# A change to a kernel

A Trainium2 kernel in raw Bass. Each change is traced through the code before it is run; then its result is given, and at the end why.

## The inputs

From the reference program:

~~~python
D_MODEL = 1024
BATCH = 1
SEQ = 512
DEPTH = 2
HEAD_DIM = 64
Q_BLOCK = 128
ROPE_THETA = 10000.0
NORM_EPS = 1e-6
A_HEADS = 4
A_V_DIM = 2 * HEAD_DIM
B_HEADS = 8
B_PATTERNS = ((128, 1), (512, 4), (2048, 16))
C_HEADS = 4
C_NOPE_DIM = 64
C_ROPE_DIM = 32
C_V_DIM = 128
C_Q_RANK = 384
C_KV_RANK = 256
D_HEADS = 4
D_HEAD_DIM = 128
MIX_WIDTH = A_HEADS * A_V_DIM + B_HEADS * HEAD_DIM
EVEN_WIDTHS = (A_HEADS * 2 * HEAD_DIM, A_HEADS * 2 * HEAD_DIM, A_HEADS * A_V_DIM,
               B_HEADS * HEAD_DIM, B_HEADS * HEAD_DIM, B_HEADS * HEAD_DIM)
ODD_WIDTHS = (C_Q_RANK, C_KV_RANK, C_ROPE_DIM,
              D_HEADS * D_HEAD_DIM, D_HEADS * D_HEAD_DIM, D_HEADS * D_HEAD_DIM)
EVEN_IN = 3072
ODD_IN = 2208
D_FF = 2816
CONV_WIDTH = 3
N_EVEN = (DEPTH + 1) // 2
N_ODD = DEPTH // 2
kernel_name = "hybrid_diff_dilated_mla_stickbreak_trunk"
_drawn_inputs = setup_inputs
def setup_inputs(seed: int = 0) -> dict:
    key = jax.random.key(seed)
    ks = iter(jax.random.split(key, 32))
    def dense(shape, fan_in):
        return jax.random.normal(next(ks), shape, jnp.float32) * (fan_in ** -0.5)
    def gain(shape):
        return 1.0 + 0.02 * jax.random.normal(next(ks), shape, jnp.float32)
    def small(shape, std):
        return std * jax.random.normal(next(ks), shape, jnp.float32)
    return {
        "x": jax.random.normal(next(ks), (BATCH, SEQ, D_MODEL), jnp.float32),
        "mix_norm_g": gain((DEPTH, D_MODEL)),
        "ffn_norm_g": gain((DEPTH, D_MODEL)),
        "final_norm_g": gain((D_MODEL,)),
        "ab_w_in": dense((N_EVEN, D_MODEL, EVEN_IN), D_MODEL),
        "a_lambda_q1": small((N_EVEN, HEAD_DIM), 0.1),
        "a_lambda_k1": small((N_EVEN, HEAD_DIM), 0.1),
        "a_lambda_q2": small((N_EVEN, HEAD_DIM), 0.1),
        "a_lambda_k2": small((N_EVEN, HEAD_DIM), 0.1),
        "a_subln_g": gain((N_EVEN, A_V_DIM)),
        "ab_w_out": dense((N_EVEN, MIX_WIDTH, D_MODEL), MIX_WIDTH),
        "cd_w_in": dense((N_ODD, D_MODEL, ODD_IN), D_MODEL),
        "c_q_norm_g": gain((N_ODD, C_Q_RANK)),
        "c_w_uq": dense((N_ODD, C_Q_RANK, C_HEADS * (C_NOPE_DIM + C_ROPE_DIM)), C_Q_RANK),
        "c_kv_norm_g": gain((N_ODD, C_KV_RANK)),
        "c_w_ukv": dense((N_ODD, C_KV_RANK, C_HEADS * (C_NOPE_DIM + C_V_DIM)), C_KV_RANK),
        "cd_w_out": dense((N_ODD, MIX_WIDTH, D_MODEL), MIX_WIDTH),
        "ffn_w_up": dense((DEPTH, D_MODEL, 2 * D_FF), D_MODEL),
        "ffn_conv_w": dense((DEPTH, CONV_WIDTH, D_FF), CONV_WIDTH),
        "ffn_conv_b": small((DEPTH, D_FF), 0.01),
        "ffn_w_down": dense((DEPTH, D_FF, D_MODEL), D_FF),
    }
def setup_inputs(seed=0):
    import zlib
    import numpy as np
    out = dict(_drawn_inputs(seed))
    spreads = {}
    factors = {'ffn_norm_g': 2.963,
     'final_norm_g': 2.995,
     'a_lambda_q1': 8.0,
     'a_subln_g': 4.072,
     'c_q_norm_g': 8.0,
     'c_kv_norm_g': 8.0,
     'ffn_conv_b': 8.0}
    for name, (base, spread) in spreads.items():
        noise = np.random.default_rng([zlib.crc32(name.encode()), seed]).standard_normal(out[name].shape)
        drawn = base * np.exp(spread * noise) if base else spread * noise
        out[name] = __import__('jax').numpy.asarray(drawn.astype(out[name].dtype))
    for name, factor in factors.items():
        out[name] = (out[name] * factor).astype(out[name].dtype)
    return out
~~~

## The kernel

This version passes the check below. Parts that the changes do not touch are left out, as marked.

~~~python
import math
from contextlib import ExitStack
import concourse.bass as bass
from concourse import mybir
SEQ, DM, DFF = 512, 1024, 2816
NT = SEQ // 128
KT = DM // 128
FT = DFF // 128
UNIT = 2048
LO_COLS = 512
IN_COLS = 4 * 384
EPS = 1e-6
# ... lines 13 to 20 left out
W_C = W_D23 + 2
W_UQ = W_C + 3
W_UKV = W_UQ + 1
W_OUT1 = W_UKV + 1
W_UP1 = W_OUT1 + 4
# ... lines 26 to 30 left out
def trunk_program(nc, x_in, weights, consts, masks, vectors, gains, out):
# ... lines 32 to 35 left out
    with ExitStack() as ctx:
# ... lines 37 to 103 left out
        q_split, k_high, k_low = (nc.alloc_sbuf_tensor_at(n, [128, 2, SEQ], f32r, offset=split_at + 4 * 2 * SEQ * j)
                                  for j, n in enumerate(("q_split", "k_high", "k_low")))
# ... lines 106 to 110 left out
        w_hi_ready, w_lo_ready, mm_done = sem("w_hi_ready"), sem("w_lo_ready"), sem("mm_done")
# ... lines 112 to 130 left out
        d_k, latent_sum, dv_copied, c_copied, c_squared, c_turned, c_hi, c_lo, q_scaled, kv_scaled, c_roped = (
            sem(n) for n in ("d_k", "latent_sum", "dv_copied", "c_copied", "c_squared", "c_turned", "c_hi", "c_lo",
# ... lines 133 to 138 left out
        block = ctx.enter_context(nc.Block())
        class Own:
            def __init__(self, eng, steps):
                self.eng, self.steps, self.n, self.shift = eng, steps, 0, 0
            def mark(self, ins):
                ins.then_inc(self.steps, 1)
                self.n += 1
                return self.n
            def wait(self, value):
                self.eng.wait_ge(self.steps, self.shift + value)
            def link(self, ins):
                self.wait(self.mark(ins))
            def loop(self, i, turns, marks):
                start, self.shift = self.n, i * marks
                def end():
                    assert self.n - start == marks, self.n - start
                    self.n, self.shift = start + turns * marks, 0
                return end
        def load_x(eng, t):
            eng.dma_start(x[:, t, :], x_in[0, t * 128:(t + 1) * 128, :]).then_inc(x_loaded[t], 16)
        def norm_base(k):
            return 4 * (k - 1)
        def unit(k):
            return k // 2, k % 2, 128 * (k // 2 + 1)
        X_STEPS, A_FREE, B_FREE = (4, 5, 7, 8), 6, 8
        FIRST_BANK = (6, 7, 2, 3)
        FIRST_TURN = (0, 2, 4, 0)
        BOTH = (0, 1)
        D_PROJECT = {0: (0, 5), 1: (5, 10), 2: (10, 15), 3: (15, 20), 4: (20, 24), 5: (24, 28), 6: (28, 32)}
        D_FILL = {7: (("q", 0, (0,)),), 8: (("q", 1, (0,)),), 9: (("q", 0, (1,)), ("q", 1, (1,))), 10: (("q", 2, BOTH),),
                  11: (("q", 3, BOTH),), 12: (("kv", 0, (0,)), ("kv", 1, (0,))), 13: (("kv", 0, (1,)), ("kv", 1, (1,))),
                  14: (("kv", 2, BOTH),), 15: (("kv", 3, BOTH),)}
        C_BANK = (0, 1, 4, 5, 2)
        UQ_BANK = (0, 1, 4, 5)
        UKV_BANK = (2, 6, 0, 4)
        O_BANK = (2, 3, 0, 1)
        def latents_ending(n):
            return [(kind, t) for kind, t, parts in D_FILL.get(n, ()) if 1 in parts]
        def d_unit(n):
            p, (i, m, w) = n // 8, unit(n % 8)
            return (p, i, m, w) if p == 0 else (p, 3 - i, m, 128 * (4 - i))
# ... lines 180 to 186 stand in the diff
        OUT_FILL = {0: 1, 2: 2, 3: 3, 4: 4, 5: 5, 7: 6}
        OUT_ADD = {0: 0, 1: 1, 3: 2, 4: 3, 5: 4, 6: 5, 8: 6}
        @block.sync
        def _(sp):
            def load(m, slot, used=UNIT):
                sp.dma_start(w_raw[:, slot, 0:used], weights[m, :, 0:used]).then_inc(w_loaded[slot], 16)
            sp.dma_start(cst[:, 0:C_CMUL], consts[:, 0:C_CMUL]).then_inc(ident_loaded, 16)
            sp.dma_start(w_raw[:, 0, 0:768], weights[0, :, 0:768]).then_inc(first_loaded, 16)
            sp.dma_start(w_raw[:, 0, 768:IN_COLS], weights[0, :, 768:IN_COLS]).then_inc(w_loaded[0], 16)
            load_x(sp, 1)
            load_x(sp, 2)
            load(1, 1, IN_COLS)
            load_x(sp, 3)
            sp.dma_start(cst[:, C_CMUL:], consts[:, C_CMUL:]).then_inc(cst_loaded, 16)
            sp.dma_start(vec[:, :], vectors).then_inc(vec_loaded, 16)
            sp.dma_start(masks_f32, masks).then_inc(mask_loaded, 16)
            with sp.Fori(1, n_tiles // 2) as j:
                for slot in range(2):
                    sp.wait_ge(w_lo_ready, 2 * j + slot - 1)
                    sp.dma_start(w_raw[:, slot, :].unsqueeze(1),
                                 weights[ds(2 * j + slot, 1), :, :].rearrange("m p n -> p m n"))\
                      .then_inc(w_loaded[slot], 16)
            if n_tiles % 2:
                sp.wait_ge(w_lo_ready, n_tiles - 2)
                load(n_tiles - 1, (n_tiles - 1) % 2)
            for t in range(NT):
                sp.wait_ge(front_scaled, t + 1)
                sp.wait_ge(src_ready, 4 * NT + t + 1)
                sp.dma_start(out[0, t * 128:(t + 1) * 128, :], final[:, t, :]).then_inc(out_stored, 16)
            sp.wait_ge(out_stored, 16 * NT)
        @block.gpsimd
        def _(pool):
            own = Own(pool, pool_own)
            def split_lo(m, slot, used=UNIT, step=LO_COLS):
                pool.wait_ge(w_hi_ready, m + 1)
                for c in range(0, used, step):
                    cols = slice(c, c + step)
                    ins = pool.tensor_tensor(w_lo[:, slot, cols], w_raw[:, slot, cols],
                                             w_hi[:, slot, cols].bitcast(f32), ALU.subtract)
                ins.then_inc(w_lo_ready, 1)
            def split_range(a, b):
                b = min(b, n_tiles)
                if a >= b:
                    return
                if a % 2:
                    split_lo(a, 1)
                    a += 1
                if b - a >= 2:
                    with pool.Fori(0, (b - a) // 2) as j:
                        for slot in range(2):
                            split_lo(2 * j + (a + slot), slot)
                if (b - a) % 2:
                    split_lo(b - 1, 0)
            def rope_tile(g, t):
                pool.wait_ge(part_sum, 4 * g + (t + 1))
                src = y[:, t, ds(384 * g, 256)].rearrange("p (m d) -> p m d", m=4)
                t1, t2 = (tmp[:, j, 256 * (t % 2):256 * (t % 2) + 256].rearrange("p (m d) -> p m d", m=4) for j in range(2))
                cos, sin = (tab[:, t, :].unsqueeze(1).broadcast_to([128, 4, 64]) for tab in (cos64, sin64))
                own.mark(pool.tensor_tensor(t1, src, cos, ALU.mult))
                own.mark(pool.tensor_tensor(t2[:, :, 0:32], src[:, :, 32:64], sin[:, :, 0:32], ALU.mult))
                own.link(pool.tensor_tensor(t2[:, :, 32:64], src[:, :, 0:32], sin[:, :, 32:64], ALU.mult))
                q_dst, k_dst = stage_q(t), stage_k(t)
                pool.tensor_tensor(q_dst, t1[:, 0:2, :], t2[:, 0:2, :], ALU.add).then_inc(rope_ready, 1)
                k1, k2 = (tt[:, 2:4, :].unsqueeze(2).broadcast_to([128, 2, 2, 64]) for tt in (t1, t2))
                pool.tensor_tensor(k_dst, k1, k2, ALU.add).then_inc(rope_ready, 1)
            pool.wait_ge(cst_loaded, 16)
            for t in range(2):
                rope_tile(0, t)
            with pool.Fori(1, 8) as g:
                end = own.loop(g - 1, 7, 12)
                pool.wait_ge(qk_turned, 3 * g)
                for t in range(NT):
                    pool.wait_ge(rope_ready, 8 * g + 2 * t - 2)
                    rope_tile(g, t)
                end()
# ... lines 262 to 268 stand in the diff
            t1 = c_tmp[:, 0, 0:128].rearrange("p (t d) -> p t d", t=NT).unsqueeze(2)
            t2 = c_tmp[:, 1, 0:128].rearrange("p (t d) -> p t d", t=NT).unsqueeze(2)
            c4, s4 = cos32.unsqueeze(2), sin32.unsqueeze(2)
            own.mark(pool.tensor_tensor(t1, kr4, c4, ALU.mult))
            own.mark(pool.tensor_tensor(t2[:, :, :, 0:16], kr4[:, :, :, 16:], s4[:, :, :, 0:16], ALU.mult))
            own.link(pool.tensor_tensor(t2[:, :, :, 16:], kr4[:, :, :, 0:16], s4[:, :, :, 16:], ALU.mult))
            own.link(pool.tensor_tensor(kr4, t1, t2, ALU.add))
            k4 = k_tok.rearrange("p t (h d) -> p t h d", h=4)
            pool.tensor_copy(k4[:, :, :, 64:96], kr4.broadcast_to([128, NT, 4, 32])).then_inc(c_roped, 1)
            for t in range(NT):
                pool.wait_ge(q_scaled, t + 1)
                q4 = q_tok[:, t, :].rearrange("p (h d) -> p h d", h=4)[:, :, 64:96]
                t1, t2 = (c_tmp[:, j, 128 * t:128 * t + 128].rearrange("p (h d) -> p h d", h=4) for j in range(2))
                c4, s4 = (tab[:, t, :].unsqueeze(1).broadcast_to([128, 4, 32]) for tab in (cos32, sin32))
                own.mark(pool.tensor_tensor(t1, q4, c4, ALU.mult))
                own.mark(pool.tensor_tensor(t2[:, :, 0:16], q4[:, :, 16:], s4[:, :, 0:16], ALU.mult))
                own.link(pool.tensor_tensor(t2[:, :, 16:], q4[:, :, 0:16], s4[:, :, 16:], ALU.mult))
                ins = pool.tensor_tensor(q4, t1, t2, ALU.add)
            ins.then_inc(c_roped, 1)
            split_range(W_OUT1, n_tiles)
        @block.scalar
        def _(sc):
            own = Own(sc, act_own)
            def split_hi(slot, fill, used=UNIT):
                sc.wait_ge(w_loaded[slot], 16 * fill)
                sc.activation(w_hi[:, slot, 0:used], w_raw[:, slot, 0:used], ACT.Copy).then_inc(w_hi_ready, 1)
            def split_piece(m, a, b, last):
                sc.wait_ge(w_loaded[m % 2], 16 * (m // 2 + 1))
                ins = sc.activation(w_hi[:, m % 2, a:b], w_raw[:, m % 2, a:b], ACT.Copy)
                if last:
                    ins.then_inc(w_hi_ready, 1)
            def split_after(n):
                if n + 2 < n_tiles:
                    sc.wait_ge(mm_done, 4 * (n + 1))
                    split_hi(n % 2, n // 2 + 2)
            def split_after_in_loop(i, n0):
                sc.wait_ge(mm_done, 8 * i + 4 * (n0 + 1))
                split_hi(n0 % 2, i + (n0 // 2 + 2))
            gains_asked = [0]
            def load_gain():
                g = gains_asked[0]
                sc.dma_start(gain[:, :], gains[:, g, :]).then_inc(gain_loaded, 16)
# ... lines 311 to 363 left out
            def late_half(l):
                n0, place = (W_OUT1, 0) if l else (W_OUT0, 4)
# ... lines 366 to 465 left out
            def attention_c(h, g):
# ... lines 467 to 470 left out
                for k in range(9):
                    if k < 8:
                        exp_unit("C", g, k)
                    if EARLY_FILL[g].get(k - 1) == 3:
                        split_after(W_OUT1)
# ... lines 476 to 588 left out
                t = j % 4
                sc.wait_ge(c_copied, j + 1)
                if j < 4:
                    sc.activation(q_tok[:, t, :], c_tok[:, t, 0:384], ACT.Square, accum_out=ss[:, j:j + 1])\
                      .then_inc(c_squared, 1)
                else:
                    sc.activation(v_tok[:, t, 0:256], c_tok[:, t, 384:640], ACT.Square, accum_out=ss[:, j:j + 1])\
                      .then_inc(c_squared, 1)
            def turned_high(c):
                sc.wait_ge(c_turned, c + 1)
                sc.activation(hT_hi[:, c, :], ps[:, C_BANK[c], :], ACT.Copy, scale=vec[:, V_CG + c:V_CG + c + 1])\
                  .then_inc(c_hi, 1)
            for n in range(17):
                if n < 16:
                    p, i, m, w = d_unit(n)
                    sc.wait_ge(d_scores, n + 1)
                    if n >= 2:
                        sc.wait_ge(d_sp, n - 1)
                    own.link(sc.activation(tmp[:, m, 0:w], ps[:, m, 0:w], ACT.Abs))
                    own.link(sc.activation(tmp[:, m, 0:w], tmp[:, m, 0:w], ACT.Exp, scale=-1.0))
                    sc.activation(tmp[:, m, 0:w], tmp[:, m, 0:w], ACT.Ln, bias=ones[:, 0:1]).then_inc(d_soft, 1)
                if n >= 1:
                    p, i, m, w = d_unit(n - 1)
                    sc.wait_ge(d_arg, n)
                    if n >= 3:
                        sc.wait_ge(d_turned, n - 2)
                    sc.activation(probs[:, m, 0:w], d_sums[:, m, 0:w], ACT.Exp).then_inc(d_exp, 1)
                if n in (0, 4):
                    sc.wait_ge(mm_done, 4 * (W_DV + 2 + n // 4))
                    split_piece(W_D23 + 1 + n // 4, 0, 1024, False)
                if n in (1, 5):
                    split_piece(W_D23 + 1 + n // 4, 1024, UNIT, True)
                if n == 2:
                    d_query(2)
                if n == 5:
                    d_query(3)
                if n == 7:
                    split_after(W_D23 + 1)
                if n < 16:
                    for what in latents_ending(n - 1):
                        square_latent(c_fill(what)[0])
# ... lines 630 to 640 stand in the diff
            sc.wait_ge(latent_sum, 8)
            split_piece(W_UKV, 0, 1536, True)
            for c in range(3, 5):
                turned_high(c)
            inverse_root(4, 8)
            split_after(W_UQ)
            for t in range(NT):
                half_high(8 + t + 1, O_BANK[t], 4, t)
            split_after(W_UKV)
            attention_c(0, 8)
            attention_c(1, 9)
            sc.preload_act_table_set("sqrt_and_others")
            late_half(1)
            norm(3, W_OUT1 + 2)
            sc.preload_act_table_set("silu_and_others")
            load_gain()
            mlp(1, W_UP1)
            for t in range(NT):
                sc.wait_ge(front_added, t + 1)
                if t >= 2:
                    sc.wait_ge(front_squared, t - 1)
                sc.activation(tmp[:, t % 2, :], x[:, t, 0:512], ACT.Square, accum_out=ss[:, 4 + t:5 + t])\
                  .then_inc(front_squared, 1)
            for t in range(NT):
                sc.wait_ge(x_done, norm_base(4) + t + 1)
                if t >= 2:
                    sc.wait_ge(ss_ready, 4 * 4 + t - 1)
                else:
                    sc.wait_ge(front_squared, t + 3)
                sc.activation(tmp[:, t % 2, :], x[:, t, 512:1024], ACT.Square, accum_out=ss[:, t:t + 1])\
                  .then_inc(ss_ready, 1)
                root(t, t + 1)
                sc.wait_ge(rstd_ready, t + 1)
                sc.activation(final[:, t, 0:512], final[:, t, 0:512], ACT.Copy, scale=rstd[:, t:t + 1])\
                  .then_inc(front_scaled, 1)
        @block.vector
        def _(ve):
            own = Own(ve, dve_own)
            roots = [0]
            norms = [0]
            turns = [0]
# ... lines 682 to 701 left out
            def split_lo(m, slot, used=UNIT):
                ve.wait_ge(w_hi_ready, m + 1)
                ve.tensor_tensor(w_lo[:, slot, 0:used], w_raw[:, slot, 0:used], w_hi[:, slot, 0:used].bitcast(f32),
                                 ALU.subtract).then_inc(w_lo_ready, 1)
# ... lines 706 to 719 left out
            def scale_x(k, t, dst):
                if dst is xn and t >= 2:
                    ve.wait_ge(turned, 8 * turns[0] + 2 * (t - 1))
                ve.scalar_tensor_tensor(xn[:, t % 2, :] if dst is xn else dst[:, t, :], x[:, t, :],
# ... lines 724 to 784 left out
            def late_half(l):
                for t in range(NT):
                    if t == 3:
                        add_early(W_OUT1 if l else W_OUT0, 7)
# ... lines 789 to 829 left out
            def attention_a(g):
                split_lo(2 * g + 3, 1, IN_COLS)
# ... lines 832 to 834 left out
                split_lo(2 * g + 4, 0, IN_COLS)
# ... lines 836 to 853 left out
            def attention_b(g, more, between={}):
                for k in range(9):
# ... lines 856 to 872 left out
                    if k == 1:
                        split_lo(2 * g + 3, 1, IN_COLS if more else UNIT)
                    if k == 5 and more:
                        split_lo(2 * g + 4, 0, UNIT if more == "last" else IN_COLS)
# ... lines 877 to 885 left out
            def attention_c(h, g):
                for s in range(2):
                    ve.wait_ge(qk_turned, 24 + 4 * (g - 8) + 2 * s + 2)
                    ve.tensor_copy(qk[0:96, 2 + s, :], ps[0:96, 5 + 2 * s, :]).then_inc(kT_ready, 1)
                    if s == 0:
                        add_early(W_OUT1, 4 * (g - 8), 2)
                for k in range(11):
# ... lines 893 to 896 left out
                    f = EARLY_FILL[g].get(k)
                    if f is not None:
                        add_early(W_OUT1, f)
# ... lines 900 to 974 left out
            first_part_low(slice(768, IN_COLS), w_lo_ready)
# ... lines 976 to 981 left out
            split_lo(1, 1, IN_COLS)
# ... lines 983 to 997 left out
            split_lo(2, 0, IN_COLS)
# ... lines 999 to 1032 left out
                    ins.then_inc(src_ready, 1)
            def sub_norms(first, steps):
                return {k: lambda n=first + j: sub_norm(n // 4, n % 4) for j, k in enumerate(steps)}
            between = {4: {3: lambda: refine(0, 16), **sub_norms(0, range(4, 9))}, 5: sub_norms(5, range(9)),
                       6: sub_norms(14, range(2))}
            for g, more in ((4, "first"), (5, "next"), (6, "last"), (7, "")):
                attention_b(g, more, between.get(g, {}))
            late_half(0)
            norm(1, W_OUT0 + 2)
            mlp(0, W_UP0)
            norm(2, W_DQK - 2)
            def d_key(h):
                ve.wait_ge(mm_done, 4 * ((W_DQK, W_DQK + 1, W_D23, W_D23 + 1)[h]) + 4)
                ve.tensor_copy(dk[:, h, :], ps[:, (1, 3, 5, 5)[h], :]).then_inc(d_k, 1)
            for h in range(2):
                d_key(h)
            for t in range(NT):
                ve.wait_ge(mm_done, 4 * (W_DV + 1) + t + 1)
                ve.tensor_copy(dv[:, t, :], ps[:, 4 + t, :]).then_inc(dv_copied, 1)
            def copy_latent(what):
                j, t, a, b = c_fill(what)
                ve.wait_ge(latent_sum, j + 1)
                ve.tensor_copy(c_tok[:, t, a:b], ps[:, 4 + j % 2, 0:b - a]).then_inc(c_copied, 1)
            def copy_turned(n):
                p, i, m, w = d_unit(n)
                ve.wait_ge(d_turned, n + 1)
                if n >= 2:
                    ve.wait_ge(d_pv, n - 1)
                ve.tensor_copy(probsT[:, m, 0:w], ps[:, 2 + m, 0:w]).then_inc(d_copied, 1)
            def copy_out(n):
                p, i, m, w = d_unit(n)
                ve.wait_ge(d_pv, n + 2)
                ve.tensor_copy(o_D[:, i, 256 * p:256 * p + 256], ps[:, 6 + n // 2 % 2, 0:256]).then_inc(d_out, 1)
            def turned_low(c):
                ve.wait_ge(c_hi, c + 1)
                ve.scalar_tensor_tensor(hT_lo[:, c, :], ps[:, C_BANK[c], :], vec[:, V_CG + c:V_CG + c + 1],
                                        hT_hi[:, c, :].bitcast(f32), ALU.mult, ALU.subtract).then_inc(c_lo, 1)
            for n in range(16):
                p, i, m, w = d_unit(n)
                ve.wait_ge(d_soft, n + 1)
                sp_ = d_sums[:, m, 0:w]
                ve.scalar_tensor_tensor(sp_, ps[:, m, 0:w], 0.0, tmp[:, m, 0:w], ALU.max, ALU.add).then_inc(d_sp, 1)
# ... lines 1075 to 1082 stand in the diff
                    copy_turned(n - 2)
                if n >= 5 and n % 2:
                    copy_out(n - 5)
                if n == 12:
                    ve.wait_ge(c_squared, 4)
# ... lines 1088 to 1094 stand in the diff
            copy_turned(15)
            copy_out(12)
            ve.wait_ge(c_squared, 8)
            variance(4, 8, 1.0 / 256)
            for c in range(3, 5):
                turned_low(c)
            copy_out(14)
            for t in range(NT):
                ve.wait_ge(mm_done, 4 * (W_C + 2) + 2 * t + 2)
                ve.tensor_scalar(q_tok[:, t, :], ps[:, UQ_BANK[t], 0:384], rstd[:, t:t + 1], None, ALU.mult)\
                  .then_inc(q_scaled, 1)
                if t == 0:
                    refine(4, 8)
            for t in range(NT):
                ve.wait_ge(mm_done, 4 * W_UKV + t + 1)
                kv = ps[:, UKV_BANK[t]:UKV_BANK[t] + 2, 0:384].rearrange("p c (h d) -> p c h d", h=2)
                ve.tensor_scalar(k_tok[:, t, :].rearrange("p (c h d) -> p c h d", c=2, h=2)[:, :, :, 0:64],
                                 kv[:, :, :, 0:64], rstd[:, 4 + t:5 + t], None, ALU.mult)
                ve.tensor_scalar(v_tok[:, t, :].rearrange("p (c h d) -> p c h d", c=2, h=2),
                                 kv[:, :, :, 64:192], rstd[:, 4 + t:5 + t], None, ALU.mult).then_inc(kv_scaled, 1)
            for t in range(NT):
                half_low(8 + t + 1, O_BANK[t], 4, t)
            for g in (8, 9):
                attention_c(g - 8, g)
            late_half(1)
            norm(3, W_OUT1 + 2)
            mlp(1, W_UP1)
            ve.wait_ge(gain_loaded, 16 * 4)
            for t in range(NT):
                ve.wait_ge(front_added, t + 1)
                own.mark(ve.tensor_tensor(final[:, t, 0:512], x[:, t, 0:512], gain[:, 0:512], ALU.mult))
            ve.wait_ge(front_squared, 4)
            own.link(ve.tensor_scalar(var[:, 4:8], ss[:, 4:8], 1.0 / DM, EPS, ALU.mult, ALU.add))
            def scale_back(t):
                ve.scalar_tensor_tensor(final[:, t, 512:1024], x[:, t, 512:1024], rstd[:, t:t + 1], gain[:, 512:1024],
                                        ALU.mult, ALU.mult).then_inc(src_ready, 1)
            for t in range(NT):
                add_to_x(W_ALL - 2, t)
                if t >= 1:
                    scale_back(t - 1)
                at = slice(t, t + 1)
# ... lines 1136 to 1148 left out
        def _(pe):
            PASSES = ((hT_hi, w_hi), (hT_hi, w_lo), (hT_lo, w_hi))
# ... lines 1151 to 1153 left out
            def turn_tile(t, source, ready, bank=None):
                bank = 2 * t if bank is None else bank
# ... lines 1156 to 1171 left out
            def last_two(n, a_part, b_part, b_ready=None, a_bank=4, a_ready=None):
                for step in ("A0", "A1", "A2", "B0", "B1", "A3", "x0", "B2", "x1", "B3"):
# ... lines 1174 to 1182 left out
                    if step == "A0":
                        pe.wait_ge(w_lo_ready, n + 1)
# ... lines 1185 to 1189 left out
                    for k, m in products:
                        if step == "B0" and (k, m) == (0, 1):
                            pe.wait_ge(w_lo_ready, n + 2)
                        h, w = PASSES[m]
# ... lines 1194 to 1200 left out
            def first_tile(tile):
                slot = tile % 2
                pe.wait_ge(w_hi_ready, tile + 1)
                for half, s in ((0, 0), (0, 1), (1, 0), (1, 1)):
# ... lines 1205 to 1212 left out
                    for k, m in products:
                        if half == 0 and s == 0 and (k, m) == (0, 1):
                            pe.wait_ge(w_lo_ready, tile + 1)
# ... lines 1216 to 1219 left out
                        h, w = PASSES[m]
# ... lines 1221 to 1230 left out
            def tokens_tile(slot, first, last, k0, nk, width, banks, before=None, offset=0, inc=1):
                for t in range(NT):
                    if before:
                        before(t)
                    for k in range(nk):
                        for n, (h, w) in enumerate(PASSES):
# ... lines 1237 to 1241 left out
            def channels(slot, s, bank, pitch=256):
                for k in range(KT):
                    for n, (h, w) in enumerate(PASSES):
# ... lines 1245 to 1270 left out
            def early_product(l, n0, place, f, bank=None):
                c, t = f // 4, f % 4
                if t == 0:
                    pe.wait_ge(w_lo_ready, n0 + c + 1)
                if l == 0:
                    pe.wait_ge(half_lo, 3 if f == 0 else 4)
                else:
                    pe.wait_ge(half_lo, 8 + min(f + 1, 4))
                if f >= 2 and bank is None:
                    pe.wait_ge(early_added, 8 * l + f - 1)
                for k in range(4):
                    for m, (h_, w_) in enumerate(PASSES):
                        ins = pe.matmul(ps[:, bank or 4 + f % 2, :], h_[:, place + k, t * 128:(t + 1) * 128],
                                        w_[:, (n0 + c) % 2, k * 512:(k + 1) * 512], start=k == 0 and m == 0,
                                        stop=k == 3 and m == 2)
                ins.then_inc(mm_done, 1)
            def project_late(l):
                n0, place, last_group = (W_OUT1, 0, 9) if l else (W_OUT0, 4, 7)
                for t in range(NT):
                    if t == 3:
                        early_product(l, n0, 0 if l == 0 else 4, 7)
# ... lines 1292 to 1296 left out
            def turn_qk(g, at_once=False, tiles=range(NT)):
                for t in tiles:
                    pe.wait_ge(rope_ready, 8 * g + (8 if at_once else 2 * t + 2))
                    for j, bank in enumerate((2, 0, 1)):
# ... lines 1301 to 1303 left out
            def part_product(g, u, bank, passes, first, last):
                half, t = u // 4, u % 4
                for k in range(4):
                    for n in passes:
                        h_, w_ = PASSES[n]
# ... lines 1309 to 1313 left out
            def part(g, u):
                if u % 4 == 0:
                    pe.wait_ge(w_lo_ready, 2 * g + (u // 4 + 1))
# ... lines 1317 to 1400 left out
                turn_qk(g + 1)
                turn_pair(g, 3)
                part(g + 2, 1)
                pair_values(g, 3)
            def attention_b(g, more):
                for k in range(10):
                    if k < 8:
                        scores("B", g, k)
                    if k == 9 and more:
                        turn_qk(g + 1)
                    if more and k in NEXT_PART:
                        part(g + 1, NEXT_PART[k])
                    if more == "last" and k == 7:
                        early_turn(0, 0)
                        early_turn(0, 1)
                    elif more and k == 7:
                        part(g + 2, PART_AFTER[k])
                    if not more and k in OUT_FILL:
                        early_product(0, W_OUT0, 0, OUT_FILL[k])
                    if 1 <= k <= 8:
                        turn_probs("B", g, k - 1)
                    if k >= 2:
                        values("B", g, k - 2)
                    if more == "last" and k == 8:
                        early_turn(0, 2)
                        early_turn(0, 3)
                if more == "last":
                    early_product(0, W_OUT0, 0, 0)
                elif more:
                    part(g + 2, PART_AFTER[9])
            def turn_heads(g, s):
                h = g - 8
                if g == 9:
                    if s == 0:
                        pe.wait_ge(early_added, 8 + 4)
                    else:
                        pe.wait_ge(o_ready, 4 * g)
                for src, bank in ((q_tok, 4 + 2 * s), (k_tok, 5 + 2 * s)):
                    for t in range(NT):
                        ins = pe.transpose(ps[0:96, bank, t * 128:(t + 1) * 128],
                                           src[:, t, (2 * h + s) * 96:(2 * h + s + 1) * 96], ident)
# ... lines 1442 to 1447 stand in the diff
                        pe.wait_ge(kT_ready, 2 * (g - 8) + m + 1)
                        if k >= 2:
                            pe.wait_ge(exp_ready, 8 * g + k - 1)
                        elif g == 8:
                            pe.wait_ge(half_lo, 8 + 3 + k)
                        pe.matmul(ps[:, m, 0:w], qk[0:96, m, i * 128:(i + 1) * 128], qk[0:96, 2 + m, 0:w],
                                  start=True, stop=False)
                        pe.matmul(ps[:, m, w - 128:w], ident_bf[:, :], mask_bf[:, M_CAUSAL:M_CAUSAL + 128],
# ... lines 1456 to 1463 stand in the diff
                    if k >= 2:
                        values("C", g, k - 2)
                if g == 8:
                    early_product(1, W_OUT1, 4, 4, 2)
                    turn_heads(9, 1)
            def mlp(l, n0):
                def pair(i, first=False):
                    for half in range(2):
                        if first and half == 0:
                            first_tile(n0)
                            continue
                        pe.wait_ge(w_lo_ready, 2 * i + (n0 + half + 1))
                        for s in range(2):
                            if half:
                                pe.wait_ge(val_bank_free[l], 2 * i + s + 1)
                            channels(half, s, ps[:, 2 * half + s:2 * half + s + 1, :])
                    pe.wait_ge(conv_done[l], 2 * i + 2)
                pair(0, first=True)
                with pe.Fori(1, FT // 2) as i:
                    pair(i)
                n1 = n0 + FT
                def down_tile(slot, parts, last, wait_w, wait_lo, beside=False):
                    pe.wait_ge(w_lo_ready, wait_w)
                    pe.wait_ge(act_lo[l], wait_lo)
                    for c, units, first, stop, incs in parts:
                        for t in range(NT):
                            if beside and t == 2:
                                pe.wait_ge(val_bank_free[l], 2 + FT)
                            for u in units:
                                for n, (h, w) in enumerate(PASSES):
                                    if beside:
                                        a = first_lo[:, u, :] if n == 2 else first_hi[:, u, :]
                                    else:
                                        a = h[:, 4 * slot + u, :]
                                    ins = pe.matmul(ps[:, 4 * c + t, :], a[:, t * 128:(t + 1) * 128],
                                                    w[:, slot, u * 512:(u + 1) * 512],
                                                    start=first and u == units[0] and n == 0,
                                                    stop=stop and u == units[-1] and n == 2)
                            if incs[t]:
                                ins.then_inc(mm_done, incs[t])
                every, four = (1, 1, 1, 1), (0, 1, 2, 3)
# ... lines 1505 to 1520 left out
            def group_0(t, half, passes=(0, 1, 2), units=range(4), inc=0):
                for n in passes:
                    pe.wait_ge(turn_lo if n == 2 else turn_hi, 2 * t + half + 1)
                    h_, w_ = PASSES[n]
# ... lines 1525 to 1548 left out
            pe.wait_ge(w_lo_ready, 1)
# ... lines 1550 to 1558 left out
            pe.wait_ge(w_lo_ready, 2)
# ... lines 1560 to 1566 left out
            pe.wait_ge(w_lo_ready, 3)
# ... lines 1568 to 1578 left out
            pe.wait_ge(w_lo_ready, W_DQK + 2)
            for s in range(2):
                channels((W_DQK + 1) % 2, s, ps[:, 2 + s:3 + s, :])
            for half in range(2):
                pe.wait_ge(w_lo_ready, W_DV + half + 1)
                tokens_tile((W_DV + half) % 2, half == 0, half == 1, 4 * half, 4, 512, range(4, 8))
            def d_project(a, b):
                for step in range(a, b):
                    block, k = step // 8, step % 8
                    tile = W_D23 + block // 2
                    if k == 0:
                        if block % 2 == 0:
                            pe.wait_ge(w_lo_ready, tile + 1)
                        pe.wait_ge((dv_copied, dv_copied, d_q, d_k)[block], (1, 2, 3, 3)[block])
                    col = 256 * k + 128 * (block % 2)
                    for n, (h, w) in enumerate(PASSES):
                        ins = pe.matmul(ps[:, 4 + block % 2:5 + block % 2, :], w[:, tile % 2, col:col + 128], h[:, k:k + 1, :],
                                        start=k == 0 and n == 0, stop=k == KT - 1 and n == 2)
                    if k == KT - 1:
                        ins.then_inc(mm_done, 2)
            def latent(what, parts):
                j, t, a, b = c_fill(what)
                width, n = b - a, W_C + (j >= 4)
                cut = 5 if j < 4 else 3
                for part in parts:
                    if t == 0:
                        pe.wait_ge(w_lo_ready, n + part + 1)
                    if part == 0 and j >= 2:
                        pe.wait_ge(c_copied, j - 1)
                    if part == 0 and j < 2:
                        pe.wait_ge((d_q, d_k)[j], 4)
                    for k in ((range(cut), range(cut, KT))[part]):
                        col = width * (k - cut * part) + (3 * 384 if j >= 4 and part == 0 else 0)
                        for m, (h, w) in enumerate(PASSES):
                            ins = pe.matmul(ps[:, 4 + j % 2, 0:width], h[:, k, t * 128:(t + 1) * 128],
                                            w[:, (n + part) % 2, col:col + width],
                                            start=k == 0 and m == 0, stop=k == KT - 1 and m == 2)
                    ins.then_inc((mm_done, latent_sum)[part], 1)
            def turn_latent(c):
                pe.wait_ge(c_copied, (4, 4, 7, 8, 8)[c])
                if c == 4:
                    pe.wait_ge(d_copied, 15)
                elif c < 2:
                    pe.wait_ge(d_arg, 15 + c)
                for t in range(NT):
                    ins = pe.transpose(ps[:, C_BANK[c], t * 128:(t + 1) * 128], c_tok[:, t, c * 128:(c + 1) * 128], ident)
                ins.then_inc(c_turned, 1)
# ... lines 1626 to 1636 stand in the diff
                ins.then_inc(mm_done, 2)
            def up_kv(t):
                if t == 0:
                    pe.wait_ge(w_lo_ready, W_UKV + 1)
                    pe.wait_ge(c_lo, 5)
                    pe.wait_ge(d_copied, 16)
                elif t == 1:
                    pe.wait_ge(d_out, 8)
                else:
                    pe.wait_ge(q_scaled, (2, 4)[t - 2])
                for c in range(2):
                    for k in range(2):
                        for m, (h, w) in enumerate(PASSES):
                            ins = pe.matmul(ps[:, UKV_BANK[t] + c, 0:384], h[:, 3 + k, t * 128:(t + 1) * 128],
                                            w[:, W_UKV % 2, k * 768 + 384 * c:k * 768 + 384 * c + 384],
                                            start=k == 0 and m == 0, stop=k == 1 and m == 2)
                ins.then_inc(mm_done, 1)
            def d_turn(n):
                p, i, m, w = d_unit(n)
                pe.wait_ge(d_exp, n + 1)
                if n >= 2:
                    pe.wait_ge(d_copied, n - 1)
                for b in range(i + 1):
                    ins = pe.transpose(ps[:, 2 + m, b * 128:(b + 1) * 128], probs[:, m, b * 128:(b + 1) * 128], ident)
                ins.then_inc(d_turned, 1)
            def d_values(n):
                p, i, m, w = d_unit(n)
                if n == 0:
                    pe.wait_ge(dv_copied, NT)
                pe.wait_ge(d_copied, n + 1)
                if m == 0 and n >= 4:
                    pe.wait_ge(d_out, (n - 2) // 2)
                for b in range(i + 1):
                    ins = pe.matmul(ps[:, 6 + n // 2 % 2, 128 * m:128 * m + 128], probsT[:, m, b * 128:(b + 1) * 128],
                                    dv[:, b, 256 * p + 128 * m:256 * p + 128 * m + 128], start=b == 0, stop=b == i)
                ins.then_inc(d_pv, 1)
            for n in range(16):
                p, i, m, w = d_unit(n)
                if n % 8 < 2:
                    pe.wait_ge(d_q, 2 * p + m + 1)
                    pe.wait_ge(d_k, 2 * p + m + 1)
# ... lines 1678 to 1685 left out
                for kind, t, parts in D_FILL.get(n, ()):
# ... lines 1687 to 1711 left out
            early_product(1, W_OUT1, 4, 0, 2)
# ... lines 1713 to 1808 left out
~~~

## The check

Each version is built for the chip and then run in the instruction-level simulator with its race detector on. The run must end, and the outputs must be finite and agree with the reference within bounds. A version can fail by a data race, a semaphore race, a deadlock, NaN or inf, wrong values, a read of memory that it has not written, or a refusal by the build. The simulator fills memory that was never written with NaN and refuses most reads of bytes that still belong to an earlier tile.

## Change 1, to the kernel above

~~~diff
--- before.py
+++ after.py
@@ -180,7 +180,7 @@
         def c_fill(what):
             kind, t = what
             return (t, t, 0, 384) if kind == "q" else (4 + t, t, 384, 672)
-        EARLY_FILL = {8: {2: 1, 4: 2, 7: 3}, 9: {3: 5, 6: 6}}
+        EARLY_FILL = {8: {1: 1, 2: 2, 7: 3}, 9: {1: 5, 7: 6}}
         NEXT_PART = {0: 2, 2: 3, 3: 4, 4: 5, 5: 6, 6: 7}
         PART_AFTER = {7: 0, 9: 1}
         MIX_BANK = (2, 3, 3, 3)
@@ -262,7 +262,7 @@
             pool.wait_ge(w_lo_ready, W_OUT0 + 2)
             split_range(W_OUT0 + 2, W_C + 2)
             split_lo(W_C + 2, (W_C + 2) % 2, 1440, 480)
-            pool.wait_ge(w_lo_ready, W_UKV)
+            split_lo(W_UQ, W_UQ % 2, 1152, 384)
             split_lo(W_UKV, W_UKV % 2, 1536)
             pool.wait_ge(c_copied, 8)
             kr4 = kr.unsqueeze(2)
@@ -630,11 +630,11 @@
                 if n == 11:
                     sc.wait_ge(mm_done, 4 * (W_C + 1))
                     split_piece(W_C + 2, 0, 1440, True)
+                if n == 12:
+                    sc.wait_ge(mm_done, 4 * (W_C + 2))
+                    split_piece(W_UQ, 0, 1152, True)
                 if n == 13:
                     inverse_root(0, 4)
-                if n == 15:
-                    sc.wait_ge(mm_done, 4 * (W_C + 2))
-                    split_piece(W_UQ, 0, 1152, True)
             for c in range(3):
                 turned_high(c)
             square_latent(7)
@@ -1075,8 +1075,8 @@
                 ve.wait_ge(d_sp, n + 1)
                 own.link(ve.tensor_tensor_scan(sp_[:, ::-1], sp_[:, ::-1], sp_[:, ::-1], 0.0, ALU.add, ALU.max))
                 ve.tensor_tensor(sp_, ps[:, m, 0:w], sp_, ALU.subtract).then_inc(d_arg, 1)
-                if n in (4, 7):
-                    d_key(2 + n // 7)
+                if n in (3, 6):
+                    d_key(1 + n // 3)
                 for what in latents_ending(n):
                     copy_latent(what)
                 if n >= 2:
@@ -1088,7 +1088,6 @@
                     variance(0, 4, 1.0 / 384)
                 if n == 14:
                     refine(0, 4)
-            split_lo(W_UQ, W_UQ % 2, 1152)
             copy_turned(14)
             for c in range(3):
                 turned_low(c)
@@ -1442,6 +1441,9 @@
                     ins.then_inc(qk_turned, 1)
             def attention_c(h, g):
                 for k in range(10):
+                    f = EARLY_FILL[g].get(k)
+                    if k == 1:
+                        early_product(1, W_OUT1, 4, f)
                     if k < 8:
                         i, m, w = unit(k)
                         pe.wait_ge(qT_ready, 2 * (g - 8) + m + 1)
@@ -1456,8 +1458,7 @@
                                   start=False, stop=True).then_inc(scores_ready, 1)
                     if k == 9 and g == 8:
                         turn_heads(9, 0)
-                    f = EARLY_FILL[g].get(k)
-                    if f is not None:
+                    if f is not None and k > 1:
                         early_product(1, W_OUT1, 4, f)
                     if 1 <= k <= 8:
                         turn_probs("C", g, k - 1)
@@ -1626,11 +1627,13 @@
             def up_q(t):
                 if t == 0:
                     pe.wait_ge(w_lo_ready, W_UQ + 1)
-                    pe.wait_ge(c_lo, 3)
+                    pe.wait_ge(c_hi, 3)
                 if t == 3:
                     pe.wait_ge(c_lo, 4)
-                for k in range(3):
-                    for m, (h, w) in enumerate(PASSES):
+                for m, (h, w) in enumerate(PASSES):
+                    if t == 0 and m == 2:
+                        pe.wait_ge(c_lo, 3)
+                    for k in range(3):
                         ins = pe.matmul(ps[:, UQ_BANK[t], 0:384], h[:, k, t * 128:(t + 1) * 128],
                                         w[:, W_UQ % 2, k * 384:k * 384 + 384],
                                         start=k == 0 and m == 0, stop=k == 2 and m == 2)
~~~

### Trace

1. The hunks in diff order.
- `EARLY_FILL` changes the k keys for f=1, 2, 5, 6. It is read by ACT, DVE and PE `attention_c`.
- Pool: `pool.wait_ge(w_lo_ready, W_UKV)` goes. `split_lo(W_UQ, ..., 1152, 384)` comes in, writing `w_lo` slot W_UQ%2 and incrementing `w_lo_ready`.
- ACT: the wait `mm_done >= 4 * (W_C + 2)` and `split_piece(W_UQ, 0, 1152, True)` move from n=15 to n=12 of the 17-turn loop.
- DVE: `d_key(2)` and `d_key(3)` move from n=4, 7 to n=3, 6. They read PSUM bank 5 and increment `d_k`.
- DVE: `split_lo(W_UQ, ...)` is removed.
- PE `attention_c`: the k=1 early product is issued before the scores of that k.
- PE `up_q`: the pass loop becomes the outer one. `c_lo >= 3` is awaited only before pass 2, and `c_hi >= 3` at the start.

2. Early products. The keys 1, 2, 7 give f=1, 2, 3, and 1, 7 give f=5, 6. No key 0 exists, so the PE issues each f once: at `k == 1` before the scores, else under `k > 1`. For f=1 the bank is 4+1=5, which held the transposed k heads of s=0. PE k=0 has m=0 and waits `kT_ready >= 1` for g=8, so DVE's copy from bank 5 is done before the product starts. For f=5, g=9, k=0 waits `kT_ready >= 3`, which is likewise DVE's copy from bank 5. `f >= 2` also waits `early_added >= 8*l + f - 1`. ACT's test for f=3 still meets k-1=7. DVE's unit lines are left out, so its full order there cannot be traced.

3. Pool split. Columns 0, 384, 768 with step 384 cover exactly 1152. The operands are SBUF tiles, as in every Pool `split_lo`. Does anything still read `w_lo` slot W_UQ%2? Its earlier tile is W_UQ-2 = W_C+1. Pool waits `w_hi_ready >= W_UQ + 1`, which ACT raises after `mm_done >= 4 * (W_C + 2)`. Part 1 of the q latents also reads tile W_C+1, but it precedes kv t=3 part 0 on the PE, where matmuls complete in program order. The slot is free. The removed wait on `w_lo_ready` had ordered DVE's increment before Pool's. Both increments now come from Pool, with UQ first.

4. ACT move: what must happen before `mm_done` reaches 4*(W_C+2)? `d_project` adds 2 for each of 4 blocks, so 8, which covers W_D23 and W_D23+1. W_C = W_D23+2, so the base is 4*W_C. In `latent`, `ins.then_inc((mm_done, latent_sum)[part], 1)` gives `mm_done` one per part 0. Counting part 0 from `D_FILL`:
- n=7: q0, count 4*W_C+1
- n=8: q1, +2
- n=10: q2, +3
- n=11: q3, +4, equal to the threshold 4*(W_C+1) that ACT awaits at n=11
- n=12: kv0 and kv1, +6
- n=14: kv2, +7
- n=15: kv3, +8

So 4*(W_C+2) is met only by kv3 part 0, issued in PE turn 15. DVE's later wait `4 * (W_C + 2) + 2 * t + 2` for `up_q` confirms that this value is the count when the latents end.

5. Can the PE reach turn 15 while ACT stands in turn 12? At ACT n=12 the last `d_soft` increment given is for unit 12, so `d_soft` is 13. ACT then blocks on `mm_done`, and its queue is strict FIFO, so the n=13 Abs/Exp/Ln does not start.

DVE n=12 needs `d_soft >= 13` and can pass it. DVE n=13 starts with `ve.wait_ge(d_soft, n + 1)`, which is 14, and stops there.

PE turn 12: kv0 has j=4 and waits `c_copied >= 3`. kv1 has j=5 and waits `c_copied >= 4`. The q copies end at DVE n=11, so both pass. PE turn 13 runs part 1 of both. PE turn 14 reaches kv2 with j=6: `if part == 0 and j >= 2: pe.wait_ge(c_copied, j - 1)`, which asks for 5.

The fifth `c_copied` is `copy_latent` of kv0. `latents_ending(13)` lists kv0 and kv1, since their part 1 sits under key 13, so DVE makes that copy in n=13, after the `d_soft >= 14` wait.

6. Does another path supply any of these? `d_soft` has one printed producer, the Ln in ACT's loop. `mm_done` could rise from `up_q`, but `latent_sum` and the latents come earlier on the PE; `up_q` itself waits `w_lo_ready >= W_UQ + 1`, which needs this very ACT split. `c_copied` rises only in `copy_latent`. The cycle is closed:
- ACT n=12 waits for `mm_done`, from PE turn 15.
- PE turn 14 waits for `c_copied` 5, from DVE n=13.
- DVE n=13 waits for `d_soft` 14, from ACT n=13.

Before the change, ACT at n=15 had already given `d_soft` 16. DVE could pass n=13, and kv3 (`c_copied >= 6`) could run. That placement had no cycle; turn 12 has one. The left-out PE lines 1678-1685 can only add waits to this chain.

7. The d_key move. Block 1 ends at step 15, in PE turn 3 (15, 20), and block 3 at step 31, in turn 6 (28, 32). DVE n=3 and n=6 wait for exactly these. Could PE need `d_copied` from the `copy_turned(n - 2)` that follows `d_key` on DVE before it gets to step 15? That depends on where `d_values` sits in the PE turn, which is left out. Bank 5 itself is guarded: block 3 waits `d_k >= 3` and latent j=1 waits `d_k >= 4`.

8. `up_q`. Each bank gets start at m=0, k=0 and stop at m=2, k=2, so the sum is the same nine products. Pass 2 alone uses `hT_lo`, and `c_lo >= 3` is awaited before it at t=0. The first passes use `hT_hi` chunks 0 to 2, guarded by `c_hi >= 3`. Bank 0 at t=0 held latent turn 0. Does DVE still read it in `turned_low(0)` while PE overwrites it? `C_BANK[0]` is 0 and `UQ_BANK[0]` is 0, and `turned_low` reads that bank up to `c_lo` 1. With only `c_hi >= 3` awaited, nothing printed in `up_q` orders that read before the new write, unless the left-out call sequence does so. This would be a possible race, but it lies after the latent loop, which step 5 shows is never left.

9. Ranking. The three-engine cycle of step 5 is certain on every schedule and comes before the bank 0 question of step 8. The forecast is that ACT, PE and DVE stop on one another at turns 12, 14 and 13.

Verdict before the run: it deadlocks (chance of passing: 3 in 100).

### Result

The version deadlocked.

~~~text
DeadlockException: Deadlock detected!
simulate(): machine quiescent with 57 timeline(s) still parked — deadlock:
  core 0 I-1236: parked on SemWait { wait: SyncWait { sync_type: semaphore, id: 114, ant_name: Some("mm_done"), wait_mode: sem_ge_imm, wait_value: Some(244), wait_reg: None }, receive_overhead_ns: 4 }
  core 0 I-2755: parked on SemWait { wait: SyncWait { sync_type: semaphore, id: 178, ant_name: Some("d_soft"), wait_mode: sem_ge_imm, wait_value: Some(14), wait_reg: None }, receive_overhead_ns: 7 }
  core 0 I-278: parked on SemWait { wait: SyncWait { sync_type: semaphore, id: 112, ant_name: Some("w_hi_ready"), wait_mode: sem_ge_imm, wait_value: Some(63), wait_reg: None }, receive_overhead_ns: 35 }
[cut]
~~~

## Trying a fix

Steps 4 and 5 found this: ACT's turn 12 parks on `mm_done` 244 = 4 * (W_C + 2), DVE on `d_soft` 14, Pool on `w_hi_ready` 63 = W_UQ + 1; the rest is cut. Turn 15 must issue the split. Step 8's bank 0 read needs `c_lo >= 1`.

~~~diff
--- before.py
+++ after.py
@@ -631,5 +631,5 @@
                     sc.wait_ge(mm_done, 4 * (W_C + 1))
                     split_piece(W_C + 2, 0, 1440, True)
-                if n == 12:
+                if n == 15:
                     sc.wait_ge(mm_done, 4 * (W_C + 2))
                     split_piece(W_UQ, 0, 1152, True)
@@ -1629,4 +1629,5 @@
                     pe.wait_ge(w_lo_ready, W_UQ + 1)
                     pe.wait_ge(c_hi, 3)
+                    pe.wait_ge(c_lo, 1)
                 if t == 3:
                     pe.wait_ge(c_lo, 4)
~~~

In turn 15 ACT has already raised `d_soft` to 16, so DVE can copy kv0 and kv1 and the PE can issue kv3 part 0. The `c_lo >= 1` wait frees bank 0 and cannot add a cycle, since `c_lo >= 3` follows in the same call. Pool keeps the low split. The remaining risk is a fault in `attention_c`, where the early products moved and DVE's unit lines are left out. Chance of passing: 82 in 100.

The patched version passed the check.

The run confirms that turn 15 breaks the cycle; it does not test `pe.wait_ge(c_lo, 1)` alone, and the patched version was not run on a chip. "Turn 15 must issue the split" is too strong: a split after the loop, before the PE's `up_q` needs it, would also break this cycle. The patch cures the fault and gives up ACT's move to turn 12. Pool's split and the reordered passes stay.

## Why change 1 failed

The rule, from the code: an engine may not await a count whose producer needs that engine's own later increments. Before the change ACT awaited part 0 of kv3 in turn 15, after that turn's Ln, so every `d_soft` increment that the DVE needed had been issued. On a chip these waits would likewise never be met, so it would hang (not run).

The trace in hindsight. Steps 4 and 5 decided it; their count and their DVE leg hold.

Step 5's exact PE stop, turn 14 on `c_copied`, rests on left-out turn ordering: `d_turn(12)` waits `d_exp` 13, which ACT has not given either, and could block first. The cycle closes either way.

Step 8's bank 0 doubt was never run alone. In the patched version `pe.wait_ge(c_lo, 1)` orders the read in `turned_low(0)` before the writes of `up_q(0)`.

Step 7's `d_key` doubt, which rested on left-out lines, and step 2's early products stand unchanged in the patched version, which settles them for the check.

To carry over. When a semaphore wait moves earlier in an engine's software-pipelined loop, count which turn of the producer supplies the value, then check that this turn needs nothing that the waiting engine issues after the wait.
